# A change to a kernel

A Trainium2 kernel in Tile. Each change is traced through the code before it is run; then its result is given, and at the end why.

## The inputs

From the reference program:

~~~python
D_MODEL = 1024
BATCH = 1
SEQ = 2048
DEPTH = 1
N_MIXERS = 2
MEM_LEN = 256
GDN_HEADS = 8
GDN_HEAD_DIM = D_MODEL // GDN_HEADS
GDN_WIDTH = GDN_HEADS * GDN_HEAD_DIM
CONV_WIDTH = 4
CHUNK = 64
DIFF_HEADS = 8
DIFF_HEAD_DIM = D_MODEL // (2 * DIFF_HEADS)
DIFF_WIDTH = 2 * DIFF_HEADS * DIFF_HEAD_DIM
Q_BLOCK = 128
MEM_HEADS = 4
MEM_HEAD_DIM = 128
MEM_WIDTH = MEM_HEADS * MEM_HEAD_DIM
D_FF = 4 * D_MODEL
ALPHA = (2.0 * DEPTH) ** 0.25
BETA_INIT = (8.0 * DEPTH) ** -0.25
LN_EPS = 1e-5
RMS_EPS = 1e-6
GDN_IN = 4 * GDN_WIDTH + 2 * GDN_HEADS + MEM_WIDTH
DIFF_IN = 3 * DIFF_WIDTH + MEM_WIDTH
GDN_CAT = GDN_WIDTH + MEM_WIDTH
DIFF_CAT = DIFF_WIDTH + MEM_WIDTH
kernel_name = 'hybrid_gdn_diffattn_memxattn_deepnorm'
_drawn_inputs = setup_inputs
def setup_inputs(seed: int = 0) -> dict:
    key = jax.random.key(seed)
    ks = iter(jax.random.split(key, 40))
    nrm = lambda shape, s: jax.random.normal(next(ks), shape, jnp.float32) * s
    gain = lambda n: 1.0 + nrm((n,), 0.02)
    bias = lambda n: nrm((n,), 0.02)
    d = D_MODEL
    inp = {}
    inp['x'] = nrm((BATCH, SEQ, d), 1.0)
    inp['mem'] = nrm((BATCH, MEM_LEN, d), 1.0)
    inp['mem_ln_g'] = gain(d)
    inp['mem_ln_b'] = bias(d)
    inp['w_mem_kv'] = nrm((d, 2 * MEM_WIDTH), d ** -0.5)
    inp['l0_w_in'] = nrm((d, GDN_IN), d ** -0.5)
    inp['l0_conv_w'] = nrm((CONV_WIDTH, 3 * GDN_WIDTH), CONV_WIDTH ** -0.5)
    inp['l0_a_log'] = jnp.log(jax.random.uniform(next(ks), (GDN_HEADS,), jnp.float32, 1.0, 16.0))
    dt = jnp.exp(jax.random.uniform(next(ks), (GDN_HEADS,), jnp.float32, math.log(1e-3), math.log(1e-1)))
    inp['l0_dt_bias'] = dt + jnp.log(-jnp.expm1(-dt))
    inp['l0_gate_norm_w'] = gain(GDN_HEAD_DIM)
    inp['l0_w_out'] = nrm((GDN_CAT, d), GDN_CAT ** -0.5 * BETA_INIT)
    inp['l0_ln1_g'] = gain(d)
    inp['l0_ln1_b'] = bias(d)
    inp['l0_w_ff1'] = nrm((d, D_FF), d ** -0.5)
    inp['l0_w_ff2'] = nrm((D_FF, d), D_FF ** -0.5 * BETA_INIT)
    inp['l0_ln2_g'] = gain(d)
    inp['l0_ln2_b'] = bias(d)
    inp['l1_w_in'] = nrm((d, DIFF_IN), d ** -0.5)
    inp['l1_lambda_q1'] = nrm((DIFF_HEAD_DIM,), 0.1)
    inp['l1_lambda_k1'] = nrm((DIFF_HEAD_DIM,), 0.1)
    inp['l1_lambda_q2'] = nrm((DIFF_HEAD_DIM,), 0.1)
    inp['l1_lambda_k2'] = nrm((DIFF_HEAD_DIM,), 0.1)
    inp['l1_subln_w'] = gain(2 * DIFF_HEAD_DIM)
    inp['l1_w_out'] = nrm((DIFF_CAT, d), DIFF_CAT ** -0.5 * BETA_INIT)
    inp['l1_ln1_g'] = gain(d)
    inp['l1_ln1_b'] = bias(d)
    inp['l1_w_ff1'] = nrm((d, D_FF), d ** -0.5)
    inp['l1_w_ff2'] = nrm((D_FF, d), D_FF ** -0.5 * BETA_INIT)
    inp['l1_ln2_g'] = gain(d)
    inp['l1_ln2_b'] = bias(d)
    return inp
def setup_inputs(seed=0):
    import zlib
    import numpy as np
    out = dict(_drawn_inputs(seed))
    spreads = {}
    factors = {'mem_ln_g': 8.0,
     'mem_ln_b': 29.39,
     'l0_gate_norm_w': 26.736,
     'l0_ln1_g': 2.709,
     'l0_ln1_b': 2.8,
     'l0_ln2_g': 8.084,
     'l0_ln2_b': 8.148}
    for name, (base, spread) in spreads.items():
        noise = np.random.default_rng([zlib.crc32(name.encode()), seed]).standard_normal(out[name].shape)
        drawn = base * np.exp(spread * noise) if base else spread * noise
        out[name] = __import__('jax').numpy.asarray(drawn.astype(out[name].dtype))
    for name, factor in factors.items():
        out[name] = (out[name] * factor).astype(out[name].dtype)
    return out
~~~

## The kernel

This version passes the check below. Parts that the changes do not touch are left out, as marked.

~~~python
from contextlib import ExitStack
import concourse.bass as bass
import concourse.tile as tile
from concourse import mybir
from concourse._compat import with_exitstack
from concourse.masks import make_identity
F32 = mybir.dt.float32
F32R = mybir.dt.float32r
AF = mybir.ActivationFunctionType
ALU = mybir.AluOpType
AX = mybir.AxisListType
P = 128
TB = 512
NC = TB // P
D = 1024
KT = D // P
H = 8
MH = 4
# ... lines 19 to 23 left out
QO, KO, VO, ZO, AO, MO = 0, 1024, 2048, 3072, 4096, 4112
# ... lines 25 to 40 left out
        self.held = False
# ... lines 42 to 47 left out
class Ref:
    def __init__(self, buf, shape, steps=(), keys=None, p0=0, off=0, dims=None):
        self.buf, self.shape, self.steps, self.keys, self.p0 = buf, tuple(shape), steps, keys, p0
# ... lines 51 to 59 left out
    def __getitem__(self, idx):
        ix = idx if isinstance(idx, tuple) else (idx,)
        shape, off, dims = [], self.off, []
        for i, n in enumerate(self.shape):
# ... lines 64 to 67 left out
            if i and self.dims is not None:
# ... lines 69 to 71 left out
                elif isinstance(ix[i], slice):
                    lo, _, st = ix[i].indices(n)
# ... lines 74 to 140 left out
    def bitcast(self, dt):
        return self._with(self.shape, self.off, self.dims, "bitcast", (dt,), {})
    def part(self, *keys):
        return Ref(self.buf, self.shape, self.steps, frozenset(keys), self.p0, self.off, self.dims)
# ... lines 145 to 169 left out
class Recorder:
    def __init__(self, nc, tc):
        self.nc, self.tc, self.ops, self.shift, self.gate, self.base, self.join = nc, tc, [], 0, None, 0, []
# ... lines 173 to 175 left out
    def buf(self, pool, shape, dtype, tag, bufs, name):
        b = Buf(pool, shape, dtype, tag, bufs, name)
        self.tags.setdefault((pool.name, tag), []).append(b)
        dims, stride = [], 1
        for n in reversed(shape[1:]):
            dims.insert(0, (n, stride))
            stride *= n
        return Ref(b, shape, dims=dims if pool.name != "dr" else None)
    def add(self, eng, fn, name, args, kw):
# ... lines 185 to 275 left out
    def issue(self):
# ... lines 277 to 291 left out
        def ahead(b):
# ... lines 293 to 301 left out
        def place(o):
            for b in o.bufs:
                if not b.held:
                    if len(slots[b.key]) <= ahead(b):
                        wait[b.key].append(o)
# ... lines 307 to 312 left out
        def again(k):
            if wait[k]:
                w, wait[k] = sorted(set(wait[k]), key=lambda q: q.i), []
# ... lines 316 to 414 left out
):
    nc = tc.nc
    S = x.shape[1]
    NB = S // TB
    xtd = xt.rearrange("(k p) s -> p k s", p=P)
# ... lines 420 to 427 left out
    dr = ctx.enter_context(tc.tile_pool(name="dr", bufs=2, space=bass.MemoryType.DRAM))
# ... lines 429 to 431 left out
    def slot(name, tag="s0", dt=F32, shape=(P, TB)):
        return rec.buf(sp, shape, dt, tag, BUFS[tag], name)
    def small(name, shape, bufs=3, dt=F32):
        return rec.buf(sm, shape, dt, name, bufs, name)
    def bank(name, tag):
        return rec.buf(ps, (P, TB), F32, tag, PBUFS[tag], name)
# ... lines 438 to 463 left out
    rec = Recorder(nc, tc)
    BN_DIM = nc.vector.BN_STATS_DIM
    nc = rec
    def spot(*key):
        rec.base = PLACE.get(key, 0)
# ... lines 469 to 491 left out
    def split(src, hi, lo, eng=None):
        nc.scalar.copy(out=hi, in_=src)
        (eng or nc.vector).tensor_tensor(out=lo, in0=src, in1=hi.bitcast(F32), op=ALU.subtract)
    def pair():
        t = rec.buf(wp, (P, 2 * 1024), F32R, "whl", NW, "whl")
        return t, t[:, :1024].part(*range(KT)), t[:, 1024:].part(*range(100, 100 + KT))
    def hilo(src, eng=None):
        t, hi, lo = pair()
# ... lines 500 to 502 left out
        hi, lo = hi.rearrange("p (k f) -> p k f", k=KT), lo.rearrange("p (k f) -> p k f", k=KT)
        return [hi[:, k].part(k) for k in range(KT)], [lo[:, k].part(100 + k) for k in range(KT)]
    def mm3(o, lh, ll, rh, rl, start, stop, **kw):
        nc.tensor.matmul(o, lh, rh, start=start, stop=False, **kw)
        nc.tensor.matmul(o, lh, rl, start=False, stop=False, **kw)
        nc.tensor.matmul(o, ll, rh, start=False, stop=stop, **kw)
# ... lines 509 to 512 left out
    wsc = [rec.buf(dr, (P, 2 * 1024), F32, "wsc%d" % u, 1, "wsc") for u in range(4 * H + MH)]
    def load_in(b, u):
        if b == 0:
            rt = rec.buf(wp, (P, 1024), F32, "wraw", NR, "wraw")
            nc.sync.dma_start(out=rt, in_=w_in[u])
            t, hi, lo = hilo(rt)
            nc.sync.dma_start(out=wsc[u], in_=t.bitcast(F32))
        else:
            t, hi, lo = pair()
            nc.sync.dma_start(out=t.bitcast(F32), in_=wsc[u])
        return as_cols(hi, lo)
# ... lines 524 to 526 left out
        hi, lo = hilo(rt)[1:]
# ... lines 528 to 564 left out
    def tok_tile(name):
        return rec.buf(tp, (P, D), F32, "tok", 8, name)
    def T_tiles():
        return [[rec.buf(tp, (P, 2, TB), F32R, "tt", 8, "T%d" % i) for _ in range(KT // 2)] for i in range(2)]
    def T_of(T, i, k):
        return T[i][k // 2][:, k % 2]
# ... lines 571 to 573 left out
    def split_in_place(hi, lo, src):
        raw = lo.bitcast(F32)
        nc.sync.dma_start(out=raw, in_=src)
        nc.scalar.copy(out=hi, in_=raw)
        nc.vector.tensor_tensor(out=lo, in0=raw, in1=hi.bitcast(F32), op=ALU.subtract)
# ... lines 579 to 605 left out
        rec.shift = -400
        w = load_cols(w_mem_k, h)
        rec.shift = 0
# ... lines 609 to 614 left out
    def memory_values():
        av = [bank("amv", "acc") for _ in range(2)]
        for kk in range(4):
            w = load_rows(w_mem_v, kk, 0)
            for m in range(2):
                for j in range(2):
                    k = kk * 2 + j
                    mm3(av[m], mx[kk][:, 0, j, m * P:(m + 1) * P], mx[kk][:, 1, j, m * P:(m + 1) * P],
                        w[0][:, j], w[1][:, j], k == 0, k == KT - 1)
        for m in range(2):
            st = [slot("mst", "th", F32R) for _ in range(2)]
            split(av[m], *st)
            for i in range(2):
                c = (2 + i) * M + m * P
                nc.sync.dma_start(out=mscr[:, :, c:c + P].rearrange("h p e -> p h e"),
                                  in_=st[i].bitcast(F32).rearrange("p (h e) -> p h e", h=MH))
    def gate_rows(a, xs, ks):
        rec.join = [q for x in xs for q, w, *_ in x.buf.log if w and q.eng == "SP"]
        rec.shift -= 9999
        for k, x in zip(ks, xs):
            q = slice(32 * (k % 4), 32 * (k % 4) + 32)
            nc.tensor.matmul(a[q], abw[:, k], x, start=k < 4, stop=k >= 4)
        rec.shift += 9999
        rec.join = []
    def gates(b, a):
        ab = slot("ab", "th")
        nc.scalar.copy(out=ab, in_=a)
        pab = bank("pab", "m")
# ... lines 643 to 645 left out
        for c in range(NC):
            nc.vector.tensor_reduce(out=pv[:, :, c], in_=pab[:, c * P:(c + 1) * P].rearrange("p (j f) -> p f j", j=4)[:, :16],
                                    op=ALU.add, axis=AX.X)
# ... lines 649 to 656 left out
        nc.vector.tensor_tensor(out=y, in0=pv[:, 0:H], in1=dtb.unsqueeze(2).to_broadcast(sh), op=ALU.add)
        eb = small("geb", sh, 1)
        nc.scalar.activation(eb, pv[:, H:2 * H], AF.Exp, scale=-1.0)
        t = small("gt", sh, 1)
        nc.vector.scalar_tensor_tensor(out=t, in0=y, scalar=-1.0, in1=y, op0=ALU.mult, op1=ALU.max)
        e = small("ge", sh, 1)
        nc.scalar.activation(e, t, AF.Exp, scale=-1.0)
# ... lines 664 to 667 left out
        nc.vector.tensor_tensor(out=s, in0=e, in1=d, op=ALU.mult)
        z = small("gz", sh, 1)
        nc.vector.tensor_tensor(out=z, in0=s, in1=s, op=ALU.mult)
        p = small("gp", sh, 1)
        nc.vector.tensor_scalar_mul(p, z, 1.0 / 17.0)
        for q in (15.0, 13.0, 11.0, 9.0, 7.0, 5.0, 3.0):
            nc.vector.scalar_tensor_tensor(out=p, in0=p, scalar=1.0 / q, in1=z, op0=ALU.add, op1=ALU.mult)
        nc.vector.scalar_tensor_tensor(out=p, in0=p, scalar=1.0, in1=s, op0=ALU.add, op1=ALU.mult)
        r = small("gr", sh, 1)
        nc.vector.tensor_scalar_max(r, y, 0.0)
        nc.vector.scalar_tensor_tensor(out=p, in0=p, scalar=2.0, in1=r, op0=ALU.mult, op1=ALU.add)
        g = small("gg", sh, 1)
        nc.vector.tensor_tensor(out=g, in0=p, in1=nea.unsqueeze(2).to_broadcast(sh), op=ALU.mult)
        pg = bank("pg", "m")
# ... lines 682 to 684 left out
        G = {}
# ... lines 686 to 696 left out
        nc.scalar.activation(G["el"].rearrange("p h c -> p (h c)"), pg[:, 32:64], AF.Exp)
        eg = small("eg", sh, 1)
        nc.scalar.activation(eg, gc, AF.Exp)
        G["neg"] = small("neg", sh, 2)
        nc.vector.tensor_scalar_mul(G["neg"], eg, -1.0)
        nc.vector.tensor_scalar_add(eb, eb, 1.0)
        G["beta"] = small("beta", sh, 2)
        nc.vector.reciprocal(G["beta"], eb)
        G["betah"] = small("betah", sh, 2)
        nc.vector.tensor_scalar_mul(G["betah"], G["beta"], 0.5)
        pt = bank("pgt", "m")
        nc.tensor.transpose(pt[:96, :P], g3.rearrange("p j h c -> p (j h c)"), ident)
        gct = small("gct", [32, P], 1)
        nc.vector.tensor_copy(gct, pt[:32, :P])
        scr = rec.buf(dr, (32, P), F32, "scr", 2, "scr")
        nc.sync.dma_start(out=scr, in_=gct)
        G["scr"] = scr
# ... lines 714 to 719 stand in the diff
        th = slot("th", "th")
        nc.scalar.activation(th, a, AF.Tanh, scale=0.5)
        nc.vector.scalar_tensor_tensor(out=c, in0=th, scalar=1.0, in1=a, op0=ALU.add, op1=ALU.mult)
        return c
    def dense(b, h, T, G, w0=None):
        res = {}
        for nm, o in (("q", QO), ("k", KO), ("v", VO)):
            w = w0 if w0 and nm == "q" else load_in(b, o // P + h)
            a = bank("a" + nm, "acc")
            project(a, w, T)
            c = slot("c" + nm, "d")
            th = slot("th", "th")
            if True:
                gi = o // P + h
                raw = rec.buf(tp, (P, TB + 3 + 56), F32, "raw", 2, "raw")
                nc.scalar.copy(out=raw[:, 3:TB + 3], in_=a)
                nc.gpsimd.tensor_copy(raw[:, 0:3], halo[:, gi].part(gi))
                if b < NB - 1:
                    nc.gpsimd.tensor_copy(halo[:, gi].part(gi), raw[:, TB:TB + 3])
                nc.scalar.activation(c, a, AF.Copy, scale=cw[:, 72 + gi:73 + gi])
                for j in range(3):
                    nc.vector.scalar_tensor_tensor(out=c, in0=raw[:, j:j + TB], scalar=cw[:, j * 24 + gi:j * 24 + gi + 1],
                                                   in1=c, op0=ALU.mult, op1=ALU.add)
                nc.scalar.activation(th, c, AF.Tanh, scale=0.5)
                nc.vector.scalar_tensor_tensor(out=c, in0=th, scalar=1.0, in1=c, op0=ALU.add, op1=ALU.mult)
            res[nm] = c
            if nm in "qk" and (b, h) not in PLAIN:
                if "kq" not in res:
                    res["kq"] = [rec.buf(tp, (P, 2, TB), F32R, "kq%d" % u, 1, "kq") for u in range(2)]
                i = "kq".index(nm)
# ... lines 750 to 752 left out
        kd = res["kd"] = slot("kd", "s0")
        for n, nm in enumerate("kq"):
            pt = bank("pt" + nm, par)
# ... lines 756 to 761 left out
            if nm == "k":
                for c in range(NC - (b == NB - 1)):
                    nc.scalar.activation(kd[:, c * P:(c + 1) * P], pt[:, c * P:(c + 1) * P], AF.Copy,
                                         scale=G["ekd"][:, h, c:c + 1])
# ... lines 766 to 771 left out
        nc.gpsimd.tensor_tensor(out=res["vbs"], in0=G["betah"][:, h], in1=rk, op=ALU.mult)
        bh = res["bh"] = small("bh", [P, NC])
        nc.gpsimd.tensor_tensor(out=bh, in0=G["beta"][:, h], in1=rk, op=ALU.mult)
        nc.gpsimd.tensor_tensor(out=bh, in0=bh, in1=rk, op=ALU.mult)
        res["nbe"] = small("nbe", [P, NC], 4)
        nc.gpsimd.tensor_tensor(out=res["nbe"], in0=bh, in1=G["neg"][:, h], op=ALU.mult)
        return res
    def invert(L, par):
        Lq = small("Lq", [P, NC, 32], 2)
        for q in range(4):
            r = slice(32 * q, 32 * q + 32)
            nc.scalar.copy(out=Lq[r], in_=L[r, :, 32 * q:32 * q + 32])
# ... lines 784 to 786 left out
        for p in range(2):
            rows = slice(64 * p + 32, 64 * p + 64)
# ... lines 789 to 796 left out
        nc.vector.scalar_tensor_tensor(out=Lc, in0=Lf[:, 16:32], scalar=half[:, 1:2], in1=Lc,
                                       op0=ALU.mult, op1=ALU.add)
        Xc = small("Xc", [P, 16, NC], 2)
        nc.vector.tensor_copy(Xc, i16.unsqueeze(2).to_broadcast([P, 16, NC]))
        B = small("Bc", [P, 16, NC], 2)
        for j in range(15):
            w = j + 1
            nc.vector.stream_shuffle(B[:, :w], Xc[:, :w], [j] * 16 + [16 + j] * 16)
            nc.vector.tensor_tensor(out=B[:, :w], in0=B[:, :w],
                                    in1=Lc[:, j:j + 1].to_broadcast([P, w, NC]), op=ALU.mult)
            nc.vector.tensor_tensor(out=Xc[:, :w], in0=Xc[:, :w], in1=B[:, :w], op=ALU.subtract)
# ... lines 808 to 867 left out
        nc.scalar.copy(out=Y3[:32, :, 32:64], in_=N3[:32])
# ... lines 869 to 872 left out
        nc.scalar.copy(out=YP[64:].part(0), in_=Y3[64:, 0:2, 64:])
# ... lines 874 to 876 left out
        nc.scalar.copy(out=Q.rearrange("p (c f) -> p c f", c=2), in_=pq)
# ... lines 878 to 889 left out
    def gdn_a(b, h, r, G):
# ... lines 891 to 917 left out
        for c0 in range(0, NC, 2):
# ... lines 919 to 929 left out
            nc.vector.tensor_tensor(out=at3[:, c0:c0 + 2], in0=pkq[:, :, 1], in1=at3[:, c0:c0 + 2], op=ALU.mult)
        Y3 = invert(dl3, par)
        pv = trans(v3, "ptv")
        vb = slot("vb", "s0")
        vb3 = v4(vb)
        for c in range(NC):
            nc.scalar.activation(vb3[:, c], pv[:, c], AF.Copy, scale=vbs[:, c:c + 1])
        qd = slot("qd", "s0")
        used = slice(0 if b else P, TB)
        nc.scalar.activation(qd[:, used], gb[:, used], AF.Exp)
        nc.vector.tensor_tensor(out=qd[:, used], in0=qd[:, used], in1=q[:, used], op=ALU.mult)
        qd3 = v4(qd)
        return dict(k3=k3, kd3=kd3, vb3=vb3, at3=at3, qd3=qd3, Y3=Y3, nbe=r["nbe"], e4=r["e4"])
    def gdn_b(b, h, A, G, z, cat):
        k3, kd3, vb3, at3, qd3, Y3, nbe, e4 = (
            A[n] for n in ("k3", "kd3", "vb3", "at3", "qd3", "Y3", "nbe", "e4"))
        sc = lambda n, c: G[n][:, h, c:c + 1]
        Sh = state[h]
        po = v4(bank("po", "pb"))
        for c in range(NC):
            pc = bank("pc", "pb")
            begun, more = b > 0 or c > 0, b < NB - 1 or c < NC - 1
            R = vb3[:, c]
            if begun:
# ... lines 954 to 956 left out
                nc.vector.scalar_tensor_tensor(out=R, in0=pc[:, 0:P], scalar=nbe[:, c:c + 1], in1=vb3[:, c],
                                               op0=ALU.mult, op1=ALU.add)
            nc.tensor.matmul(pc[:, P:2 * P], Y3[:, c], R, start=True, stop=True)
            vt = small("vt", [P, P], 2)
            nc.scalar.copy(out=vt, in_=pc[:, P:2 * P])
# ... lines 962 to 964 left out
            if more and begun:
                nc.vector.scalar_tensor_tensor(out=Sh, in0=Sh, scalar=sc("el", c), in1=pc[:, 2 * P:3 * P],
                                               op0=ALU.mult, op1=ALU.add)
            elif more:
# ... lines 969 to 972 left out
        nc.gpsimd.tensor_tensor(out=m4, in0=m4, in1=e4, op=ALU.add)
        ro = small("ro", [P, NC])
        nc.gpsimd.tensor_tensor(out=ro, in0=m4, in1=mhalf, op=ALU.pow)
        on = slot("on", "on")
        on3 = v4(on)
        for c in range(NC):
            nc.scalar.activation(on3[:, c], po[:, c], AF.Copy, scale=ro[:, c:c + 1])
        pt = bank("pto", "pb")
        for c in range(NC):
            nc.tensor.transpose(pt[:, c * P:(c + 1) * P], on3[:, c], ident)
        nc.vector.scalar_tensor_tensor(out=cat, in0=pt, scalar=gnwh, in1=z, op0=ALU.mult, op1=ALU.mult)
    def mem_proj(b, h, T):
        w = load_in(b, 4 * H + h)
        a = bank("amq", "acc")
        project(a, w, T)
        mq, mkv = (rec.buf(tp, (P, 2, TB), F32R, "tok", 8, n) for n in ("mq", "mkv"))
# ... lines 989 to 991 left out
    def mem_attn(h, mq, mkv, cat):
        scale = P ** -0.5
        t = tok_tile("pr")
        pr = [t[:, j * TB:(j + 1) * TB].rearrange("p (t m) -> p t m", t=2).part(j) for j in range(2)]
        for j in range(2):
            sps = bank("sps", MB).rearrange("p (t m) -> p t m", t=2)
            for t in range(2):
                c = 2 * j + t
                mm3(sps[:, t], mq[:, 0, c * P:(c + 1) * P], mq[:, 1, c * P:(c + 1) * P], mkv[:, 0, :M], mkv[:, 0, M:], True, True)
# ... lines 1001 to 1003 left out
            nc.vector.tensor_scalar_mul(nm, mx, -scale)
            su = small("su", [P, 2])
            for t in range(2):
                nc.scalar.activation(pr[j][:, t], sps[:, t], AF.Exp, bias=nm[:, t:t + 1], scale=scale,
                                     accum_out=su[:, t:t + 1])
            rc = small("rc", [P, 2])
            nc.vector.reciprocal(rc, su)
            for t in range(2):
                nc.scalar.activation(pr[j][:, t], pr[j][:, t], AF.Copy, scale=rc[:, t:t + 1])
        pm = [rec.buf(tp, (P, 2, TB), F32R, "tok", 8, "pm") for m in range(2)]
        for m in range(2):
            pT = bank("pmT", MB)
            for c in range(NC):
                nc.tensor.transpose(pT[:, c * P:(c + 1) * P], pr[c // 2][:, c % 2, m * P:(m + 1) * P], ident)
            split(pT, pm[m][:, 0], pm[m][:, 1])
        po = bank("pmo", MB)
        for m in range(2):
            mm3(po, mkv[:, 1, m * P:(m + 1) * P], mkv[:, 1, M + m * P:M + (m + 1) * P], pm[m][:, 0], pm[m][:, 1], m == 0, m == 1)
        nc.vector.tensor_copy(cat, po)
    MB = "m"
    PLAIN = {(1, 5), (1, 6), (1, 7), (3, 7)}
# ... lines 1025 to 1031 stand in the diff
             ("S4", "B22", "A", True, (0, 1)))
    HU = FF // 512
    NP = FF // 256
    tsc = {(u, i): rec.buf(dr, (P, 1024), F32, "tsc%d%s" % (u, i), 1, "tsc")
           for u in range(HU) for i in ("T1", "T2", "T3", "T4")}
    xsc = {}
    def sub(o, x, y, op=ALU.subtract):
        nc.vector.tensor_tensor(out=o, in0=x, in1=y, op=op)
    def quad_sums(B, src, dst, j):
        c = slice(j * TB, (j + 1) * TB)
        for n in range(4):
            nc.sync.dma_start(out=B[n], in_=src[n // 2, n % 2][:, c])
        for i, o, x, y in (("T1", 0, 1, 0), ("T3", 1, 3, 1), ("T2", 3, 3, 0), ("T4", 2, 2, 3)):
            sub(B[o], B[x], B[y])
            nc.sync.dma_start(out=dst[i][:, c].part(j), in_=B[o])
    def keep_sums(u, j):
        quad_sums([slot("wq", "d") for _ in range(4)],
                  {(h, n): w_ff2[u + HU * h, n] for h in range(2) for n in range(2)},
                  {i: tsc[u, i] for i in ("T1", "T2", "T3", "T4")}, j)
    OK = ((0, 1, 2, 3, 8, 9), (4, 5, 6, 7, 10, 11))
    OU = ((0, 1, 4), (2, 3, 5))
    wos = {(u, i): rec.buf(dr, (P, 1024), F32, "wos%d%s" % (u, i), 1, "wos")
           for u in range(3) for i in ("T1", "T2", "T3", "T4")}
    xo, Xd = {}, {}
    LATE = (7, 11)
    def keep_out_sums(u, j):
        B = [t[:, n * TB:(n + 1) * TB].part(n) for t in
             (rec.buf(wp, (P, 1024), F32, "wraw", NR, "wq") for _ in range(2)) for n in range(2)]
        quad_sums(B, {(h, n): w_out[OU[h][u], n] for h in range(2) for n in range(2)},
                  {i: wos[u, i] for i in ("T1", "T2", "T3", "T4")}, j)
    EARLY = 3
    wfs = {(p, n): rec.buf(dr, (P, 2 * 1024), F32, "wfs%d%d" % (p, n), 1, "wfs") for p in range(EARLY) for n in range(4)}
# ... lines 1064 to 1067 left out
    def keep_ff(p):
        r0, r1 = raw_ff(p), raw_ff(p + NP)
        (a11, a12), (a21, a22) = ([r[:, i * TB:(i + 1) * TB].part(i) for i in range(2)] for r in (r0, r1))
        w = {}
        def place(n, i, src):
            if n not in w:
                w[n] = [rec.buf(tp, (P, 1024), F32R, "tok", 8, "wk") for _ in range(2)]
            split(src, *(t[:, i * TB:(i + 1) * TB].part(i) for t in w[n]))
        def store(n, half=2):
            for u in range(2):
                nc.sync.dma_start(out=wfs[p, n][:, u * 1024:u * 1024 + half * TB].part(u),
                                  in_=w[n][u][:, :half * TB].bitcast(F32))
        place(0, 0, a11)
        place(0, 1, a12)
        store(0)
        place(1, 1, a22)
        sub(a22, a21, a22, ALU.add)
        sub(a21, a11, a21)
        sub(a11, a22, a11)
        place(1, 0, a11)
        store(1)
        sub(a12, a12, a11)
        place(2, 0, a22)
        place(2, 1, a12)
        store(2)
        place(3, 0, a21)
        store(3, 1)
    def cat_tile():
        t = tok_tile("cat")
        return [t[:, n * TB:(n + 1) * TB].part(n) for n in range(2)]
    def deliver(i, k, c, x):
        h = int(k in OK[1])
        n = OK[h].index(k)
# ... lines 1101 to 1106 left out
        if i == 0:
            keep(("A11", "A12")[h], c)
        elif h == 0:
            fetch("A11", x)
            sub(x, x, c)
            keep("S3", x)
        else:
            keep("A22", c)
            y, z = cat_tile()
            fetch("S3", x)
            fetch("A11", y)
            fetch("A12", z)
            sub(x, c, x)
            if k in (6, 7):
                Xd[k] = slot("xh", "d", F32R), slot("xl", "s0", F32R)
                split(x, *Xd[k])
            else:
                keep("S2", x)
            sub(y, y, x, ALU.add)
# ... lines 1126 to 1128 left out
        rec.gate = None
    def halves(tag, n, dt=F32R):
        for _ in range(n):
# ... lines 1132 to 1135 left out
        for _ in range(n):
# ... lines 1137 to 1143 left out
    def second_half(ys, T0d, B, between):
# ... lines 1145 to 1154 left out
        K2 = range(KT // 2)
# ... lines 1156 to 1187 left out
    def ff1(s, ys, T0d, B):
        for n, _, _, _, _ in SEVEN:
# ... lines 1190 to 1216 left out
        def rest(p):
# ... lines 1218 to 1227 left out
            else:
                r0, r1 = raw(p), raw(p + NP)
                a11, a12 = (r0[:, c].part(i) for i, c in enumerate((K0, K1)))
                a21, a22 = (r1[:, c].part(i) for i, c in enumerate((K0, K1)))
# ... lines 1232 to 1278 left out
            keep("A11", p, c00)
            product(a, w["S4"], "B22", True, True)
            nc.scalar.activation(c01, a, AF.Relu)
            nc.scalar.activation(c01, c01, AF.Square)
            s1, s2 = (rec.buf(tp, (P, TB + 3 + 56), F32, "raw", 2, "hs")[:, :TB] for _ in range(2))
            sub(s1, c01, c11, ALU.add)
            keep("S1", p, s1)
            sub(c01, c00, c01)
            keep("S3", p, c01)
            sub(s2, s1, c00)
            keep("S2", p, s2)
            sub(c10, c10, s2)
            keep("S4", p, c10)
        second_half(ys, T0d, B, lambda: [begin(p) for p in range(early)])
        for p in range(NP):
            spot(s, p, "F")
            rest(p)
            spot(None)
# ... lines 1297 to 1299 left out
    def ff2(s, x1d):
        ys = [tok_tile("y") for _ in range(2 * NC)]
        fresh = [[True, True] for _ in range(2 * NC)]
        gb = []
        def tokens(ts):
            for t in ts:
                nc.sync.dma_start(out=ys[t], in_=x1d[t])
        n1 = {}
        def rows1(ts):
            for i, v in enumerate((ln1_g, ln1_b)):
                for nh in range(2):
                    c = slice(nh * TB, (nh + 1) * TB)
                    if (i, nh) not in n1:
                        n1[i, nh] = slot("ln1", "iv")
                        nc.sync.dma_start(out=n1[i, nh], in_=v[c].partition_broadcast(P))
                    for t in ts:
                        yh = ys[t][:, c].part(nh)
                        nc.vector.tensor_tensor(out=yh, in0=yh, in1=n1[i, nh], op=(ALU.mult, ALU.add)[i])
        def affine(v, tag):
            t = rec.buf(tp, (P, D), F32, tag, 1, "l2" + tag)
            nc.sync.dma_start(out=t, in_=v.partition_broadcast(P))
            gb.append(t)
        def add(t, nh, a):
            yh = ys[t][:, nh * 512:(nh + 1) * 512].part(nh)
            nc.vector.scalar_tensor_tensor(out=yh, in0=yh, scalar=ALPHA if fresh[t][nh] else 1.0, in1=a,
                                           op0=ALU.mult, op1=ALU.add)
            fresh[t][nh] = False
        def norm2(t):
            layer_norm(ys[t], gb[0], gb[1], od[2 * s * NC + t])
        def xpart(n, u, last):
            src = xsc[n][:, 2 * u:2 * u + 2].part(2 * u, 2 * u + 1)
            if not last:
                hi, lo = (rec.buf(tp, (P, 2, TB), F32R, "tt", 8, "X%d" % i) for i in range(2))
                split_in_place(hi, lo, src)
                return [(hi[:, j], lo[:, j]) for j in range(2)]
            r = []
            for j in range(2):
                hi, lo = slot("xh", "d", F32R), slot("xl", "s0", F32R)
                split_in_place(hi, lo, xsc[n][:, 2 * u + j].part(2 * u + j))
                r.append((hi, lo))
            return r
        def wpart(n, u):
            if n in ("T1", "T2", "T3", "T4"):
                t, hi, lo = pair()
                split_in_place(hi, lo, tsc[u, n])
                return hi.rearrange("p (k f) -> p k f", k=2), lo.rearrange("p (k f) -> p k f", k=2)
            return load_rows(w_ff2, u + HU * (n[1] == "2"), int(n[2]) - 1)
        banks, pe_op = {}, [None, None]
        tags = {"A": ("ga0", "ga1", "pb", "pb"), "B": ("acc", "acc", "acc", "m")}
        tags["C"] = tags["B"]
        for n, (xn, wn, bn, on, (th, nh)) in enumerate(SEVEN):
            if not on:
                banks[bn] = [bank("f2" + bn, g) for g in tags[bn]]
            last = n == len(SEVEN) - 1
            LT = (4 if 2 * s + 2 >= NB else 3) if last else 0
            xs, ws = {}, {}
            def part(u, t):
                if u not in xs:
                    if last:
                        rec.gate = pe_op[1]
                    xs[u] = xpart(xn, u, last)
                    rec.gate = None
                    ws[u] = wpart(wn, u)
                for j in range(2):
                    h, l = xs[u][j]
                    mm3(banks[bn][t], h[:, t * P:(t + 1) * P], l[:, t * P:(t + 1) * P], ws[u][0][:, j], ws[u][1][:, j],
                        u == 0 and j == 0 and not on, u == HU - 1 and j == 1, skip_group_check=on)
            for u in range(HU - LT):
                rec.gate = pe_op[0]
                if n < 2 and u > 3:
                    tokens((4 * n + u - 4,))
                if n < 2 and u > 3:
# ... lines 1372 to 1377 stand in the diff
                    pe_op[0] = rec.ops[-1]
                    if n == 5 and u == 1:
                        pe_op[1] = rec.ops[-1]
                    if u == HU - 1:
                        add(NC * th + t, nh, banks[bn][t])
                if last and u < 4:
                    next_block(2 * s + 2, u)
                    if u == 3:
                        next_block(2 * s + 2, 4)
            if last:
                for t in range(NC):
                    for u in range(HU - LT, HU):
                        part(u, t)
                    rec.shift = -40 if t == NC - 1 else 0
                    add(NC * th + t, nh, banks[bn][t])
                    norm2(t)
# ... lines 1394 to 1400 stand in the diff
            nc.sync.dma_start(out=raw[i * KT:(i + 1) * KT].part(i), in_=v.rearrange("(k p) -> k p", p=P))
        pt = bank("pln", "m")
        nc.tensor.transpose(pt[:, :4 * KT], raw, ident[:4 * KT, :4 * KT])
        nc.vector.tensor_copy(lnc, pt[:, :4 * KT])
    def first_tokens():
        a = bank("warm", "m")
        for _ in range(10):
            nc.tensor.matmul(a[:, :P], ones, ones, start=True, stop=True)
        T, xs = T_tiles(), []
        rt = rec.buf(wp, (P, KT, P), F32, "wraw", NR, "wraw")
        wt, hi, lo = pair()
        hi, lo = hi.rearrange("p (k f) -> p k f", k=KT), lo.rearrange("p (k f) -> p k f", k=KT)
        for k in range(KT):
            if k % 2 == 0:
                xj = tok_tile("xj").rearrange("p (k f) -> p k f", k=2)
            if k in W0K:
                w = slice(k, W0K[k])
                kw = range(k, W0K[k])
                nc.sync.dma_start(out=rt[:, w].part(*kw), in_=w_in[0].rearrange("p (k f) -> p k f", k=KT)[:, w])
                split(rt[:, w].part(*kw), hi[:, w].part(*kw), lo[:, w].part(*(100 + i for i in kw)))
            xk = xj[:, k % 2].part(k % 2)
            nc.sync.dma_start(out=xk, in_=xtd[:, k, 0:TB])
            split(xk, T_of(T, 0, k), T_of(T, 1, k))
            xs.append(xk)
        nc.sync.dma_start(out=abw[:, :, :16], in_=w_ab.rearrange("p (k f) -> p k f", k=KT))
        ahead["ab"] = bank("aab", "acc")
        gate_rows(ahead["ab"], xs, range(KT))
        nc.sync.dma_start(out=wsc[0], in_=wt.bitcast(F32))
        return T, ([hi[:, k].part(k) for k in range(KT)], [lo[:, k].part(100 + k) for k in range(KT)])
    ahead = {}
    def next_block(b, step):
        if b >= NB:
            return
        if step < 4:
            if step == 0:
                ahead["T"], ahead["x"], ahead["ab"] = T_tiles(), [], bank("aab", "acc")
            k = 2 * step
            c = slice(b * TB, (b + 1) * TB)
            if b % 2:
                xj = rec.buf(wp, (P, 1024), F32, "wraw", NR, "xj").rearrange("p (k f) -> p k f", k=2)
                nc.sync.dma_start(out=xj, in_=xtd[:, k:k + 2, c])
                split(xj, *(t[step] for t in ahead["T"]))
                ahead["x"] += [xj[:, j] for j in range(2)]
                batch = 4
            else:
                for j in range(2):
                    xj = slot("xj", "s0")
                    nc.sync.dma_start(out=xj, in_=xtd[:, k + j, c])
                    split(xj, *(T_of(ahead["T"], i, k + j).part(j) for i in range(2)))
                    ahead["x"].append(xj)
                batch = KT
            n = len(ahead["x"])
# ... lines 1453 to 1459 stand in the diff
        r, A, z = {}, {}, {}
        for t in range(H + 2):
            spot(b, t, "B")
            if t >= 2:
                c = cat_tile()
                gdn_b(b, t - 2, A.pop(t - 2), G, z.pop(t - 2), c[0])
                deliver(i, t - 2, *c)
            spot(b, t, "A")
            if 1 <= t <= H:
                A[t - 1] = gdn_a(b, t - 1, r.pop(t - 1), G)
            spot(b, t, "D")
            if t < H:
                r[t] = dense(b, t, T, G, None if t else w0)
            spot(b, t, "Z")
# ... lines 1474 to 1481 stand in the diff
            spot(b, t, "Y")
            if b == 0 and t >= MEMORY:
                memory(t - MEMORY)
            spot(b, t, "K")
            if b == 1 and t in KEEP_FF:
                rec.shift = 100
                rec.gate = rec.ops[-1]
                keep_ff(KEEP_FF[t])
                rec.shift, rec.gate = 0, None
            spot(b, t, "O")
            if b == 1 and 1 <= t <= 6:
                rec.gate = None
                keep_out_sums((t - 1) // 2, (t - 1) % 2)
                rec.gate = None
        spot(None)
    OUT = (("A11", "B11", "E", (), False), ("A12", "B21", "F", (), False), ("S2", "T2", "A", ((1, 0),), False),
           ("S3", "T3", "C", ((1, 1),), False), ("S1", "T1", "A", ((1, 1),), True), ("S4", "B22", "A", ((0, 1),), True),
           ("A22", "T4", "C", ((1, 0),), True))
# ... lines 1500 to 1502 left out
    def out_seven(s, x1d, T0d):
        ys = [tok_tile("y") for _ in range(2 * NC)]
        fresh = [[True, True] for _ in range(2 * NC)]
        E, F = [], []
        def add(t, nh, a):
            yh = ys[t][:, nh * 512:(nh + 1) * 512].part(nh)
            nc.vector.scalar_tensor_tensor(out=yh, in0=yh, scalar=ALPHA if fresh[t][nh] else 1.0, in1=a,
                                           op0=ALU.mult, op1=ALU.add)
            fresh[t][nh] = False
        def operand(n, name, u):
            if name == "S2" and u == 1:
                return [Xd[6], Xd[7]]
            if not XH[n][u]:
                x = []
                for j in range(2):
                    k = 2 * u + j
                    hi = slot("xh", "d" if n % 2 or k < 5 else "on", F32R)
                    lo = slot("xl", "s0" if n == 5 else "s0", F32R)
                    split_in_place(hi, lo, xo[name][:, k].part(k))
                    x.append((hi, lo))
                return x
            hi, lo = (rec.buf(tp, (P, 2, TB), F32R, g, 8 if g == "tt" else 1, "X%d" % i) for i, g in enumerate(XH[n][u]))
            split_in_place(hi, lo, xo[name][:, 2 * u:2 * u + 2].part(2 * u, 2 * u + 1))
            return [(hi[:, j], lo[:, j]) for j in range(2)]
        def weights(name, u):
            if name[0] == "T":
                t, hi, lo = pair()
                split_in_place(hi, lo, wos[u, name])
                return hi.rearrange("p (k f) -> p k f", k=2), lo.rearrange("p (k f) -> p k f", k=2)
            return load_rows(w_out, OU[int(name[1]) - 1][u], int(name[2]) - 1)
        banks, xs, ws, held = {}, {}, {}, {}
        at = {"A": ("acc", "acc", "acc", "m"), "C": ("pb", "pb", "ga0", "ga1")}
        def part(n, t, u, first, last):
            xn, wn, bn, outs, on = OUT[n]
            if (n, u) not in xs:
                rec.gate = held.get(GATE.get(n))
                spot(s, n, u, "X")
                xs[n, u] = operand(n, xn, u)
                spot(s, n, u, "W")
                ws[n, u] = weights(wn, u)
                spot(None)
                rec.gate = None
            x, w = xs[n, u], ws[n, u]
            if (bn, t) not in banks:
                banks[bn, t] = bank("ao", at[bn][t] if bn in at else "acc")
            a = banks[bn, t]
            for j in range(2):
                h, l = x[j]
                mm3(a, h[:, t * P:(t + 1) * P], l[:, t * P:(t + 1) * P], w[0][:, j], w[1][:, j],
                    first and j == 0 and not on, last and j == 1, skip_group_check=on)
            held.setdefault((n, t), rec.ops[-1])
            if not last:
                return
            if bn == "E":
                E.append(slot("e", "d"))
                nc.scalar.copy(out=E[t], in_=a)
            if bn == "F":
                F.append(slot("f", "s0"))
                sub(F[t], a, E[t], ALU.add)
            for th, nh in outs:
                add(NC * th + t, nh, a)
# ... lines 1564 to 1574 left out
        T = T_tiles()
        def first(t):
            spot(s, t, "n")
            standardize(ys[t], x1d[t])
            spot(None)
            if t % 2:
                keep_T(ys, T, T0d, t // 2)
        def rows(th):
            rec.gate = held[GATE["y", th]]
            for t in range(NC):
                nc.sync.dma_start(out=ys[NC * th + t], in_=xd[2 * s * NC + NC * th + t])
            rec.gate = None
        def sums(th):
            for t in range(NC):
                if not th:
                    add(t, 0, F[t])
                for nh in range(1 - th, 2):
                    add(NC * th + t, nh, E[t])
# ... lines 1593 to 1600 left out
        rec.shift = 100
        sums(1)
        rec.shift = 0
        wide(4, (1,))
        rec.shift = 100
        sums(0)
        rec.shift = 0
# ... lines 1608 to 1610 left out
        return ys[NC:], T
    def keep_T(ys, T, T0d, tp):
        c = slice(tp * 2 * P, (tp + 1) * 2 * P)
        for k in range(0, KT, 2):
            pt = bank("pt", ("acc", "m")[k // 2 % 2])
# ... lines 1616 to 1619 left out
            st = slot("st", "th")
            for j in range(2):
                affine_T(st[:, 2 * j * P:2 * (j + 1) * P], pt[:, 2 * j * P:2 * (j + 1) * P], k + j)
            hi, lo = (T[i][k // 2][:, :, c].part(tp) for i in range(2))
            split(st.rearrange("p (k f) -> p k f", k=2), hi, lo)
            nc.sync.dma_start(out=T0d[:, k:k + 2, c].part((k // 2, tp)), in_=st.rearrange("p (k f) -> p k f", k=2))
    for s in range(NB // 2):
        x1d = [rec.buf(dr, (P, D), F32, "x1d%d" % t, 1, "x1d") for t in range(2 * NC)]
        T0d = rec.buf(dr, (P, KT, TB), F32, "T0d", 1, "T0d")
        for n in ("A11", "A12", "A22", "S1", "S2", "S3", "S4"):
            xo[n] = rec.buf(dr, (P, 6, TB), F32, "xo" + n, 1, "xo")
        inv = inverse_tiles()
        for i in range(2):
            b = 2 * s + i
            if b == 0:
                T, w0 = first_tokens()
                columns()
                G = gates(b, ahead["ab"])
            else:
                T, w0, G = ahead["T"], ahead["w0"], ahead["G"]
            mixer(b, T, w0, G)
            if i == 0:
                for k in range(5):
                    next_block(b + 1, k)
# ... lines 1644 to 1649 stand in the diff
    def cols(w):
        return w.reshape(KT, P, -1, P).transpose(2, 1, 0, 3).reshape(-1, P, KT * P)
    def rows(w):
        return w.reshape(-1, 2, P, w.shape[1] // 512, 512).transpose(0, 3, 2, 1, 4).reshape(-1, w.shape[1] // 512, P, 1024)
    i = {k: np.asarray(v) for k, v in i.items()}
    w = i["l0_w_in"]
    d = {
        "x": i["x"],
        "xt": i["x"][0].T,
        "mem": i["mem"],
        "mem_ln_g": i["mem_ln_g"],
        "mem_ln_b": i["mem_ln_b"],
        "w_mem_k": cols(i["w_mem_kv"][:, :MH * P]),
        "w_mem_v": rows(i["w_mem_kv"][:, MH * P:]),
        "w_in": cols(np.concatenate([w[:, :AO], w[:, MO:]], axis=1)),
        "w_ab": w[:, AO:MO].reshape(KT, P, 16).transpose(1, 0, 2).reshape(P, KT * 16),
        "conv_w": i["l0_conv_w"].reshape(96, P).T,
# ... lines 1667 to 1678 left out
def kernel(**inputs):
# ... lines 1680 to 1685 left out
    for name, a in layouts(inputs).items():
        arrays[f"in_{name}_dram"] = a
        args.append(nc.dram_tensor(f"in_{name}_dram", a.shape, _mybir.dt.from_np(a.dtype), kind="ExternalInput").ap())
    args.append(nc.dram_tensor("out_0_dram", arrays["in_x_dram"].shape, _mybir.dt.float32, kind="ExternalOutput").ap())
# ... lines 1690 to 1693 left out
~~~

## The check

Each version is built for the chip and then run in the instruction-level simulator with its race detector on. The run must end, and the outputs must be finite and agree with the reference within bounds. A version can fail by a data race, a semaphore race, a deadlock, NaN or inf, wrong values, a read of memory that it has not written, or a refusal by the build. The simulator fills memory that was never written with NaN and refuses most reads of bytes that still belong to an earlier tile. Tile gives a tile its slot at its first write; tiles of one tag take their slots in the order in which the code first writes them, while other ready work may be reordered; a deadlock over slots is found when the kernel is built.

## Change 1, to the kernel above

~~~diff
--- before.py
+++ after.py
@@ -714,6 +714,10 @@
         return G
     KQE = nc.vector
     def gate(b, h, T):
+        if b in Z_BLOCKS and h < 2 * ZH:
+            c = slot("cz", "d")
+            nc.sync.dma_start(out=c, in_=zsc[b, h])
+            return c
         a = bank("az", "acc")
         project(a, load_in(b, ZO // P + h), T)
         c = slot("cz", "d")
@@ -1025,7 +1029,7 @@
     KEEP_FF = {2: 0, 3: 1, 4: 2}
     Z_AT = {i + 1: (i,) for i in range(H)}
     MEMORY = 1
-    MEM_AT = {5: 0, 6: 1, 7: 2, 8: 3}
+    MEM_AT = {b: {5 + (b == 3) + h: h for h in range(MH)} for b in range(NB)}
     W0K = {0: 2, 2: 4, 4: 8}
     SEVEN = (("A11", "B11", "A", False, (0, 0)), ("S3", "T3", "C", False, (1, 1)), ("S2", "T2", "A", True, (1, 0)),
              ("A22", "T4", "C", True, (1, 0)), ("S1", "T1", "A", True, (1, 1)), ("A12", "B21", "B", False, (0, 0)),
@@ -1372,6 +1376,11 @@
                     rows1((4 * n + u - 4,))
                 if n == 3 and u in (2, 3):
                     affine(*((ln2_g, "kq0"), (ln2_b, "kq1"))[u - 2])
+                if s == 0 and (n, u) in SUMS_AT:
+                    spot(n, u, "zS")
+                    i = SUMS_AT.index((n, u))
+                    (gate_weight_sums if i < ZH else gate_token_sums)(i if i < ZH else i - ZH)
+                    spot(None)
                 rec.gate = None
                 for t in range(NC):
                     part(u, t)
@@ -1394,7 +1403,92 @@
                     rec.shift = 0
             if xn == "S1":
                 for t in range(NC):
+                    rec.shift = 30 + 45 * t
                     norm2(NC + t)
+                rec.shift = 0
+    Z_BLOCKS = (2, 3)
+    ZH = 2
+    SUMS_AT = ((2, 0), (2, 4), (3, 0), (3, 3), (3, 6), (4, 1))
+    zsc = {(b, h): rec.buf(dr, (P, TB), F32, "zsc%d%d" % (b, h), 1, "zsc") for b in Z_BLOCKS for h in range(2 * ZH)}
+    zws = {n: rec.buf(dr, (P, ZH * TB), F32, "zws" + n, 1, "zws") for n in ("T1", "T2", "T3", "T4")}
+    zxs = {n: rec.buf(dr, (P, KT // 2, TB), F32, "zxs" + n, 1, "zxs") for n in ("S1", "S2", "S3", "S4", "A22")}
+    def gate_weight_sums(j):
+        w = [w_in[ZO // P + j + ZH * nh] for nh in range(2)]
+        quad_sums([slot("wq", "d") for _ in range(4)],
+                  {(h, nh): w[nh][:, h * TB:(h + 1) * TB] for h in range(2) for nh in range(2)},
+                  {n: zws[n][:, j * TB:(j + 1) * TB] for n in zws}, 0)
+    def gate_token_sums(k):
+        a11, a12, a21, a22 = (slot("xq", "d") for _ in range(4))
+        for b, lo, hi in zip(Z_BLOCKS, (a11, a21), (a12, a22)):
+            for x, kk in ((lo, k), (hi, k + KT // 2)):
+                nc.sync.dma_start(out=x, in_=xtd[:, kk, b * TB:(b + 1) * TB])
+        nc.sync.dma_start(out=zxs["A22"][:, k].part(k), in_=a22)
+        sub(a22, a21, a22, ALU.add)
+        sub(a21, a11, a21)
+        sub(a11, a22, a11)
+        sub(a12, a12, a11)
+        for n, x in (("S1", a22), ("S3", a21), ("S2", a11), ("S4", a12)):
+            nc.sync.dma_start(out=zxs[n][:, k].part(k), in_=x)
+    def gate_seven(T):
+        K2 = KT // 2
+        def tokens(n):
+            if n in ("A11", "A12"):
+                ks = range(K2 * (n == "A12"), K2 * (n == "A12") + K2)
+                return [(T_of(T, 0, k), T_of(T, 1, k)) for k in ks]
+            x = []
+            for k in range(K2):
+                hi, lo = slot("xh", "d", F32R), slot("xl", "s0", F32R)
+                split_in_place(hi, lo, zxs[n][:, k].part(k))
+                x.append((hi, lo))
+            return x
+        def weights(n):
+            w = []
+            for jp in range(ZH // 2):
+                t, hi, lo = pair()
+                if n[0] == "T":
+                    split_in_place(hi, lo, zws[n][:, jp * 2 * TB:(jp + 1) * 2 * TB].part(2 * jp, 2 * jp + 1))
+                else:
+                    h, nh = int(n[1]) - 1, int(n[2]) - 1
+                    for i in range(2):
+                        for u, v in enumerate((hi, lo)):
+                            c = slice(u * 1024 + h * TB, u * 1024 + (h + 1) * TB)
+                            nc.sync.dma_start(out=v[:, i * TB:(i + 1) * TB].bitcast(F32),
+                                              in_=wsc[ZO // P + 2 * jp + i + ZH * nh][:, c])
+                w += [(hi[:, i * TB:(i + 1) * TB], lo[:, i * TB:(i + 1) * TB]) for i in range(2)]
+            return w
+        def finish(th, nh, j, a, c):
+            g = slot("th", "th")
+            nc.scalar.activation(g, a, AF.Tanh, scale=0.5)
+            nc.vector.scalar_tensor_tensor(out=c, in0=g, scalar=1.0, in1=a, op0=ALU.add, op1=ALU.mult)
+            nc.sync.dma_start(out=zsc[Z_BLOCKS[th], nh * ZH + j], in_=c)
+        tags = {"A": ("ga0", "ga1", "pb", "pb"), "B": ("acc", "acc", "acc", "m")}
+        tags["C"] = tags["B"]
+        banks, held, met = {}, {}, set()
+        for n, (xn, wn, bn, on, q) in enumerate(SEVEN):
+            spot(n, 0, "zX")
+            x = tokens(xn)
+            spot(n, 0, "zW")
+            w = weights(wn)
+            spot(None)
+            if not on:
+                banks[bn] = [bank("az", g) for g in tags[bn]]
+            for j in range(ZH):
+                a = banks[bn][j]
+                for k in range(K2):
+                    c = slice(k * P, (k + 1) * P)
+                    mm3(a, w[j][0][:, c], w[j][1][:, c], *x[k], k == 0 and not on, k == K2 - 1, skip_group_check=on)
+                if q == (0, 1):
+                    finish(*q, j, a, slot("cz", "d"))
+                elif (q, j) not in met:
+                    met.add((q, j))
+                    if j % 2 == 0:
+                        t = tok_tile("z")
+                        for i in range(2):
+                            held[q, j + i] = t[:, i * TB:(i + 1) * TB].part(i)
+                    nc.scalar.copy(out=held[q, j], in_=a)
+                else:
+                    sub(held[q, j], a, held[q, j], ALU.add)
+                    finish(*q, j, held[q, j], held[q, j])
     def columns():
         raw = small("lnr", [4 * KT, P], 1)
         for i, v in enumerate((ln1_g, ln1_b, mem_ln_g, mem_ln_b)):
@@ -1453,7 +1547,8 @@
             if n % batch == 0:
                 gate_rows(ahead["ab"], ahead["x"][n - batch:], range(n - batch, n))
         else:
-            ahead["w0"] = load_in(b, 0)
+            if b != Z_BLOCKS[0]:
+                ahead["w0"] = load_in(b, 0)
             ahead["G"] = gates(b, ahead["ab"])
     def mixer(b, T, w0, G):
         i = b % 2
@@ -1474,8 +1569,8 @@
             for n in Z_AT.get(t, ()):
                 z[n] = gate(b, n, T)
             spot(b, t, "M")
-            if t in MEM_AT:
-                h = MEM_AT[t]
+            if t in MEM_AT[b]:
+                h = MEM_AT[b][t]
                 c = cat_tile()
                 mem_attn(h, *mem_proj(b, h, T), c[0])
                 deliver(i, H + h, *c)
@@ -1644,6 +1739,9 @@
         ys, T = out_seven(s, x1d, T0d)
         ff1(s, ys, T0d, first_half(T))
         ff2(s, x1d)
+        if s == 0:
+            gate_seven(ahead["T"])
+            ahead["w0"] = load_in(Z_BLOCKS[0], 0)
     rec.issue()
 def layouts(i):
     import numpy as np
~~~

### Trace

1. The hunks, in order.
 - `gate`: for `b` in (2, 3) and `h < 4`, a "d" slot is filled from DRAM `zsc[b, h]` in place of a projection.
 - `MEM_AT` becomes one map per block. Block 3 uses t = 6..9, the others 5..8.
 - `ff2`: at six (n, u) points with s = 0, weight sums or token sums are issued. The `norm2` calls after S1 get shifts.
 - New names: `zsc`, `zws`, `zxs`, two summing functions and `gate_seven` (tags d, s0, whl, th, tok; PSUM tags ga0, ga1, pb, acc, m).
 - `next_block(2, 4)` no longer loads `w0`; the main loop calls `gate_seven` and then loads it.
 - `mixer` uses `MEM_AT[b]`.

2. Are the weight sums right? `w[nh] = w_in[24 + j + 2*nh]`, and column half h (512 wide) holds k tiles 4h..4h+3, so `src[h, nh]` is B(h+1)(nh+1). `quad_sums` gives B0 = B12-B11 = T1, B1 = B22-B12 = T3, B3 = B22-T1 = T2, B2 = B21-T2 = T4. With its last argument 0 the column slice is 0:512, inside each 512-wide view. The four names of `zws` match those stored.

3. `quad_sums` labels both stores `.part(0)`, for j = 0 and for j = 1, while the reader asks for `.part(0, 1)`. Could the j = 1 store be missed? Both writers carry key 0, which the reader's set contains, so the overlap exists for each. The coarser label can only add an order between the two stores. Columns 0:512 and 512:1024 are both filled, and the reader takes 0:1024.

4. Token sums: k runs 0..3. For block 2, a11 takes tile k and a12 tile k+4; for block 3, a21 and a22 likewise. A22 is stored before `sub(a22, a21, a22, ALU.add)` overwrites it with S1. Then a21 = A11-A21 = S3, a11 = S1-A11 = S2, a12 = A12-S2 = S4. The store of A22 and the later overwrite are a read then a write of one tile, which the framework's semaphores order.

5. Does every sum run? `SUMS_AT` has six entries. Indices 0 and 1 go to weights j = 0, 1; indices 2..5 go to tokens k = 0..3. Their n is 2, 3 or 4, none the last product, so LT = 0. `HU` is D_FF/512 = 8, assuming FF equals the reference's 4096, and u in {0, 4, 0, 3, 6, 1} is reached each time. All `zws` and `zxs` bytes therefore have writers before `gate_seven`.

6. Run of `SEVEN`.
 - A = A11·B11, copied for (0,0).
 - C = S3·T3, copied for (1,1).
 - A += S2·T2, copied for (1,0).
 - C += A22·T4, added to (1,0) and finished.
 - A += S1·T1, added to (1,1) and finished.
 - B = A12·B21, added to (0,0) and finished.
 - A += S4·B22 finishes (0,1).
 With T4 = B21-T2 these are the Winograd forms, signs included. Each of the three held quadrants meets exactly two products.

7. Operands: `mm3(a, w[j][0][:, c], w[j][1][:, c], *x[k], ...)` has a 128-column stationary slice and a 512-column moving tile, so the output is features by tokens, as `project` leaves it for `gate`. For B11, B21 and B22 the slice is `u*1024 + h*TB`: hi at 0 or 512, lo at 1024 or 1536, agreeing with `wsc`'s two halves. `wsc[24..27]` was stored by `load_in(0, ...)` when block 0's gates ran. The copy moves data already rounded by `split`.

8. PSUM flags: `start` is true only at k = 0 of a product with `on` false, one group per bank. Later products onto A or C issue without it. The Trainium skill's PSUM page says such a matmul adds where the bits are set; the first product set all 512 columns, and ScalarE or VectorE reads between do not change bits. Are those reads ordered against the next TensorE write? It is a tracked read/write pair on one PSUM tile, so yes.

9. Unused banks: `[bank("az", g) for g in tags[bn]]` makes four buffers, and `ZH` = 2 touches only the first two: ga0, ga1 for A, two acc for B and for C. Two pb, plus one acc and one m per B or C, never get a write. Tile gives a slot only at a first write, so they occupy nothing there. The recorder's `ahead(b)` could count a never-held buffer against later tiles of its tag; the lines deciding that are left out. This stays a risk, not a finding.

10. Slots: `tokens` takes four "d" and four "s0" per product. The last product of `ff2` for s = 0 keeps three u's, six of each, so at least six exist. In product seven `cz` also needs a "d" while four xh live, but the j = 1 matmuls use another bank and do not wait for it, so xh drains. Three "tok" tiles follow the eight `ys`, which `norm2` releases. One `pair()` per product fits a pool that `ff2` fills with several `ws`. No circular wait appears.

11. `finish` writes `zsc[Z_BLOCKS[th], nh*2 + j]` for th, nh, j in {0, 1}: all eight buffers. `(tanh(a/2)+1)*a` equals the former gate. In-place `held` has equal in1 and out patterns. `gate` reads heads 0..3 after that in both blocks, and heads 4..7 still project.

12. `w0`: block 1 and block 3 pass `b != 2` and load in `next_block`. Block 2 is set after `gate_seven`, before `mixer(2)` reads `ahead["w0"]`. `ahead["T"]` at that call is block 2's, made in `ff2`'s last product, where X operands use slots rather than "tt". A11 and A12 take k 0..3 and 4..7 of it.

13. Block 3's memory heads at t = 6..9 lie inside `range(H + 2)`. At t = 9, `deliver(1, 7)` precedes `deliver(1, 11)`, and block 2 already wrote S3, A11 and A12 for both. `Xd[6]` and `Xd[7]` still exist before `out_seven`.

14. The shifts 30 + 45t alter priority of `norm2` and return to 0; no data dependence is removed.

15. The algebra, writers and flags close on printed lines. The riskiest new accesses are the reads of `zws`, closed by the shared key 0 and by both columns being stored in `ff2`. What remains is the unseen treatment of the never-written banks, where a stall would be the failure. The forecast is a pass.

Verdict before the run: it passes the check (chance of passing: 70 in 100).

### Result

The version passed the check.

## Why change 1 passed

A near version read memory that it had not written, or went out of bounds:

~~~text
RuntimeError: Attempt to read data for sbuf tensor z_15346 (id: 2169) accessed memory that's potentially conflicting with
  - y_13403 (line 46, id: 1894)
~~~

From that version to this one:

~~~diff
--- before.py
+++ after.py
@@ -1480,5 +1480,6 @@
                 if q == (0, 1):
                     finish(*q, j, a, slot("cz", "d"))
-                elif (q, j) not in held:
+                elif (q, j) not in met:
+                    met.add((q, j))
                     if j % 2 == 0:
                         t = tok_tile("z")
~~~

The easiest place to break was the test that decides which of two products writes a half of a `z` tile first. At j = 0 the loop `for i in range(2)` puts both `held[q, 0]` and `held[q, 1]` in the dictionary, though only half 0 is written then.

With the near version's `elif (q, j) not in held`, j = 1 of the same product already finds its key. It takes the else branch, `sub(held[q, j], a, held[q, j], ALU.add)`, and reads the half that no instruction has written. The message names just such a read: tensor `z_15346` conflicts with `y_13403`, the earlier tile whose bytes lie there. Both `ys` and `z` come from `tok_tile`.

`(q, j) not in met` with `met.add((q, j))` marks a half only when its own j is handled, so j = 0 and j = 1 each begin with `nc.scalar.copy(out=held[q, j], in_=a)`, and only the second product of the quadrant adds.

The deciding rule comes from the check, which refuses most reads of bytes that still belong to an earlier tile; the message reports such a read. The order of the dictionary entries comes from the code.

On a chip. No chip run of this version is shown, and a pass in the simulator leaves that open.

The trace in hindsight. The forecast was right, but the deciding place was passed over. Step 6 says "Each of the three held quadrants meets exactly two products", which is true, yet no step runs j = 0 and j = 1 through the `met` test, and step 15 names the `zws` reads as riskiest.

Step 13 is false: "block 2 already wrote S3". Block 2 has i = 0 and keeps only A11 or A12; S3 is kept by block 3, under `elif h == 0`, at deliver(1, 3) and deliver(1, 9), before deliver(1, 7) and deliver(1, 11).

Step 10 is false where it says that `tokens` takes four "d" and four "s0" "per product": for A11 and A12 it returns views of `T` and takes no slot, so the count holds for five of the seven products.

Step 9 rested on left-out lines and step 10 on unseen slot counts. The pass settles both doubts for this build: the unwritten banks cause no deadlock.

To carry over. When a change fills a dictionary with several parts of a tile at once and uses that dictionary to tell a first write from an add, run every part's first trip and check that the part itself was written before it is read.
